# A change to a kernel

A Trainium2 kernel in raw Bass. Each change is traced through the code before it is run; then its result is given, and at the end why.

## The inputs

From the reference program:

~~~python
D_MODEL = 1024
BATCH = 1
SEQ = 256
DEPTH = 1
DEC_BATCH = 8
DEC_SEQ = 8
PAST_LEN = 2048
PAGE_SIZE = 128
GLA_HEADS = 4
GLA_DK = D_MODEL // 8
GLA_DV = D_MODEL // 4
GLA_KEY = GLA_HEADS * GLA_DK
GLA_VAL = GLA_HEADS * GLA_DV
GATE_RANK = 16
GATE_NORMALIZER = 16.0
GLA_CHUNK = 64
RMS_EPS = 1e-6
POOL_GROUPS = 4
POOL_WIDTH = D_MODEL // 2
POOL_GC = POOL_WIDTH // POOL_GROUPS
POOL_WINDOWS = (2, 4, 8, 16)
POOL_WMAX = 16
POOL_BUF = POOL_WMAX - 1
N_EXPERTS = 32
TOP_K = 4
D_FF = D_MODEL
SWIGLU_LIMIT = 7.0
GLU_ALPHA = 1.702
MOE_BLOCK = 128
LN_EPS = 1e-5
DEEPNORM_ALPHA = (2.0 * DEPTH) ** 0.25
DEEPNORM_BETA = (8.0 * DEPTH) ** -0.25
IN_SIZES = (GLA_KEY, GLA_KEY, GLA_VAL, GATE_RANK, GLA_VAL, POOL_WIDTH, D_MODEL, D_MODEL)
N_IN = sum(IN_SIZES)
kernel_name = 'gla_pool_gated_moe_deepnorm_step'
~~~

The reference program's inputs, by name, type and shape:

~~~text
x_prompt: float32 [1, 256, 1024]
x_sample: float32 [8, 8, 1024]
state_gla: float32 [1, 8, 4, 128, 256]
state_pool: float32 [1, 8, 15, 512]
w_in: float32 [1, 1024, 5648]
w_gk2: float32 [1, 16, 512]
b_gk: float32 [1, 512]
gla_norm_w: float32 [1, 256]
w_branch_gla: float32 [1, 1024, 1024]
w_pool_grp: float32 [1, 4, 128, 128]
pool_scale: float32 [1, 512]
w_branch_pool: float32 [1, 512, 1024]
b_gates: float32 [1, 2048]
w_out: float32 [1, 1024, 1024]
ln1_g: float32 [1, 1024]
ln1_b: float32 [1, 1024]
w_router: float32 [1, 1024, 32]
b_router: float32 [1, 32]
w_gu: float32 [1, 32, 1024, 2048]
b_gu: float32 [1, 32, 2048]
w_down: float32 [1, 32, 1024, 1024]
b_down: float32 [1, 32, 1024]
ln2_g: float32 [1, 1024]
ln2_b: float32 [1, 1024]
~~~

## The kernel

This version passes the check below. Parts that the changes do not touch are left out, as marked.

~~~python
from contextlib import ExitStack
import concourse.bass as bass
from concourse import mybir
D = 1024
KC = D // 128
NP, B, L = 256, 8, 8
NS = B * L
NT = NP + NS
HEADS, DK, DV = 4, 128, 256
C = 64
PBUF = 15
NE, TOPK = 32, 4
# ... lines 13 to 15 left out
ALPHA = 2.0 ** 0.25
LIMIT, GLU_ALPHA = 7.0, 1.702
RMS_EPS, LN_EPS = 1e-6, 1e-5
TILES = [(0, 128), (128, 128), (256, 64)]
# ... lines 20 to 34 left out
UNIT_NO = {u: n for n, u in enumerate(MIX_UNITS)}
# ... lines 36 to 39 left out
PRODUCTS = ([("k", i) for i in range(4)] + [("lr",)] + [("q", 0)]
# ... lines 41 to 52 left out
            + [("rk", 1), ("cnt",), ("gwt",)])
NO = {p: n for n, p in enumerate(PRODUCTS)}
# ... lines 55 to 63 left out
UNIT_SEQ = {unit_at(n): n for n in range(NE * EXP_UNITS)}
# ... lines 65 to 67 left out
for _name, _n in (("ident", 128), ("ones", 128), ("pmask", 128), ("smask", 64), ("upto", 128),
# ... lines 69 to 71 left out
def constants():
# ... lines 73 to 79 left out
    put("ident", p[:, None] == i)
# ... lines 81 to 133 left out
SLOT_T = 8376
WS = 8696
LOW1 = 8704
SG = 9728
# ... lines 138 to 150 left out
def build(nc, x_p, x_s, state_gla, state_pool, w_gk2, w_grp,
# ... lines 152 to 159 left out
    with ExitStack() as ctx:
# ... lines 161 to 168 left out
        ar = ctx.enter_context(nc.sbuf_tensor("arena", [128, ARENA], f32))
# ... lines 170 to 173 left out
        ps = [ctx.enter_context(nc.psum_tensor(f"bank{i}", [128, 512], f32)) for i in range(8)]
        def reg(at, n, *dims, p=128, p0=0):
            v = ar[p0:p0 + p, at:at + n]
            if len(dims) == 1:
                v = v.rearrange("p (a b) -> p a b", a=dims[0])
            if len(dims) == 2:
                v = v.rearrange("p (a b c) -> p a b c", a=dims[0], b=dims[1])
            return v
# ... lines 182 to 184 left out
        ident = cst("ident")
# ... lines 186 to 217 left out
        spb = reg(SP, 512, p=B * PBUF)
        wgrp = reg(SP + 512, 512, 4)
        wrt = reg(WRT, 256, KC)
        pool_out_p = ar[0:PBUF, SP + 1024:SP + 1536]
        pool_out_s = ar[0:NS, SS:SS + 512]
        ln1 = (reg(KR, D), reg(BB, D))
        ln2 = (reg(LN2, D), reg(LN2 + D, D))
        LN2_FREE = (NE - 1) * UP_UNITS + 1
        LATER_AT = SLOTS - EXP_UNITS
        wlr = reg(KE, KC * 16, KC)
        wgk2 = ar[0:16, KE + 128:KE + 640]
        lrt = ar[0:16, KE + 640:KE + 960]
        x_raw = x_alone[:, :].rearrange("p (c t) -> p c t", c=KC)
        bdn_rows = ar[0:3 * NE, BDR:BDR + D]
        bdn_parts = ar_r[0:3 * NE, RES:RES + D]
        gw3 = reg(SG, 9 * NE, 3, 3)
        gwt = ar_r[0:3 * NE, GWT:GWT + NT]
        bgu = reg(BGU, 512, 16)
        cols = reg(COLS, 26)
        dec = reg(DEC, 48, HEADS)
        brt = reg(BR, NE)
        y = reg(Y, 3 * D, 3)
        hrow = y
        h_parts = ([ar_r[:, HIGH_H + t * D:HIGH_H + (t + 1) * D] for t in range(3)],
                   [ar_r[:, at:at + D] for at in (LOW0, LOW1, LOW2)])
        xgt = reg(XGT, 2048, KC)
        onehot = ar_r[:, OH:OH + 768].rearrange("p (a t s) -> p a t s", a=2, t=3)
        ident_r = ar_r[:, IDR:IDR + 128]
        actt = reg(ACTT, 512, KC)
        g1 = reg(G1, 512, KC)
        u1 = reg(U1, 512, KC)
        sg = reg(SG, 512, KC)
# ... lines 250 to 252 left out
        slot_t = (ar_r[:, SLOT_T:SLOT_T + NT], ar_r[:, GWT:GWT + NT])
# ... lines 254 to 275 left out
        bank_full = [sem(f"bank{i}_full") for i in range(8)]
        bank_free = [sem(f"bank{i}_free") for i in range(8)]
# ... lines 278 to 332 left out
        soft4_done = sem("soft4_done")
        gwt_ready = sem("gwt_ready")
        lists_ready = sem("lists_ready")
        yb_full = sem("yb_full")
        yb_used = sem("yb_used")
# ... lines 338 to 347 left out
        ident_ready = sem("ident_ready")
        rows_zero = sem("rows_zero")
        bdn_high = sem("bdn_high")
        bdn_ready = sem("bdn_ready")
        gw_step = sem("gw_step")
# ... lines 353 to 362 left out
        gate_ready = sem("gate_ready")
        swish_ready = sem("swish_ready")
# ... lines 365 to 369 left out
        def full(name):
            n = NO[name]
            return bank_full[n % 8], n // 8 + 1
        def freed(name):
            return bank_free[NO[name] % 8]
        def bank(name):
            return ps[NO[name] % 8]
# ... lines 377 to 392 left out
        for n, (kind, i) in enumerate(MIX_UNITS[:NSPLIT - 2]):
# ... lines 394 to 428 left out
        ex = [ps[(i + EX0) % 8] for i in range(8)]
        block = ctx.enter_context(nc.Block())
        @block.sync
        def _(sp):
# ... lines 433 to 435 left out
            for n, (kind, i) in enumerate(MIX_UNITS):
# ... lines 437 to 465 left out
            first = UNIT_SEQ[(True, 3, 0)]
            for n in range(SLOTS, first):
                next_unit(n)
            with sp.Fori(0, (NE - 3) // PERIOD) as loop:
                m = sp.snap(loop)
                for n in range(first, first + PERIOD * EXP_UNITS):
# ... lines 472 to 493 left out
        def _(pool):
# ... lines 495 to 537 left out
            for t in range(2):
                pool.wait_ge(y_scaled, t + 1)
                for half in range(2):
                    part = y[:, t, half * 512:(half + 1) * 512]
# ... lines 542 to 544 left out
        def _(pe):
            mm = nc.tensor.matmul
            def claim(name):
                n = NO[name]
                if n >= 8:
                    pe.wait_ge(bank_free[n % 8], n // 8)
                return ps[n % 8]
# ... lines 552 to 554 left out
            def weights_times(kind, i, rhs, chunks=KC, per_unit=2, between=None):
# ... lines 556 to 559 left out
                f0 = (i % per_unit) * 128
# ... lines 561 to 636 left out
            for t, (t0, n) in enumerate(TILES):
                o = claim(("kt", t))
                for h in range(HEADS):
                    last = nc.tensor.transpose(o[0:n, h * 128:(h + 1) * 128], k[:, h, t0:t0 + n], ident)
                last.then_inc(full(("kt", t))[0], 1)
            for h in range(HEADS):
                outs = [claim(("o", h, vc)) for vc in range(2)]
                pe.wait_ge(ss_in[h], 16)
                def old_states(vc):
                    def one(b):
                        s0 = NP + b * L
                        mm(outs[vc][:, s0:s0 + L], ss_st[h % 2][:, b, vc * 128:(vc + 1) * 128],
                           q[:, h, s0:s0 + L], start=b == 0, stop=False, skip_group_check=True)
                    return one
                weights_times("g", 2 * h, xt, between=old_states(0))
# ... lines 652 to 654 left out
                for half in range(2):
                    o = claim(("kv", h, half))
                    for c2 in range(2):
                        p0 = half * C
                        last = mm(o[:, c2 * DV:(c2 + 1) * DV], klt[p0:p0 + C, c2, h * 128:(h + 1) * 128],
                                  v[p0:p0 + C, c2, h * DV:(h + 1) * DV], start=True, stop=True)
                    last.then_inc(full(("kv", h, half))[0], 1)
                weights_times("g", 2 * h + 1, xt, between=old_states(1))
# ... lines 663 to 665 left out
                for vc in range(2):
                    o = outs[vc]
                    f0 = h * DV + vc * 128
                    for t, (t0, n) in enumerate(TILES):
                        mm(o[:, t0:t0 + n], v[0:n, t, f0:f0 + 128], at_[0:n, t, h * n:(h + 1) * n],
                           start=False, stop=False, skip_group_check=True)
                    for c in range(1, NP // C):
                        last = mm(o[:, c * C:(c + 1) * C], sp_st[:, h % 2, c - 1, vc * 128:(vc + 1) * 128],
# ... lines 674 to 677 left out
                for i in range(4):
                    o = claim(("kvs", h, i))
                    for half in range(2):
                        last = mm(o[:, half * DV:(half + 1) * DV], klm[:, 2 * i + half, :],
# ... lines 682 to 686 left out
                o = claim(("rms", h))
                for vc in range(2):
                    last = mm(o[:, 0:NT], cst("ones"), sq[:, vc, :], start=vc == 0, stop=vc == 1)
# ... lines 690 to 696 left out
            o = claim(("pb",))
            for g in range(4):
                last = nc.tensor.transpose(o[:, g * 120:(g + 1) * 120], spb[:, g * 128:(g + 1) * 128],
                                           ident[0:120, 0:120])
            last.then_inc(full(("pb",))[0], 1)
            pe.wait_ge(u_ready, 4)
            o = claim(("up",))
            for g in range(4):
                last = nc.tensor.transpose(o[0:PBUF, g * 128:(g + 1) * 128], up_pad[:, g, NP:NP + PBUF], ident)
            last.then_inc(full(("up",))[0], 1)
            pe.wait_ge(po_ready, 1)
            o = claim(("us",))
            for g in range(4):
                last = nc.tensor.transpose(o[0:NS, g * 128:(g + 1) * 128], po[:, g, NP:NT], ident)
# ... lines 711 to 713 left out
            for g in range(4):
                pe.wait_ge(po_ready, g + 2)
                o = claim(("grp", g))
                mm(o[:, 0:NT], wgrp[:, g, :], po[:, g, :], start=True, stop=True).then_inc(full(("grp", g))[0], 1)
# ... lines 718 to 722 left out
            def turn_h(t, h_count):
                n = TILES[t][1]
                for half in range(2):
                    pe.wait_ge(h_ready, h_count + half)
                    o = claim(("ht", t, half))
                    for c in range(4):
                        f0 = (4 * half + c) * 128
                        last = nc.tensor.transpose(o[:, c * n:(c + 1) * n], hrow[0:n, t, f0:f0 + 128], ident[0:n, 0:n])
                    last.then_inc(full(("ht", t, half))[0], 1)
            def router(t, ht_count):
                t0, n = TILES[t]
                pe.wait_ge(ht_ready, ht_count)
                o = claim(("lg", t))
                for c in range(KC):
                    last = mm(o[0:n, 0:NE], ot[:, c, t0:t0 + n], wrt[:, c, :], start=c == 0, stop=c == KC - 1)
                last.then_inc(full(("lg", t))[0], 1)
            def ranks(t, mask_count):
                pe.wait_ge(mask_ready, mask_count)
                o = claim(("rk", t))
                before = ORDER[:ORDER.index(t)]
                for s in before:
                    n = TILES[s][1]
                    mm(o[:, 0:NE], cst("ones", p=n), msk[0:n, s, :], start=s == ORDER[0], stop=False)
                n = TILES[t][1]
                mm(o[:, 0:NE], cst("upto", p=n), msk[0:n, t, :], start=not before, stop=True)\
                    .then_inc(full(("rk", t))[0], 1)
            def released(i):
                n = (i + EX0) % 8
                pe.wait_ge(bank_free[n], LAST_USE[n])
            def first_gather(tiles, half, first):
                for c in range(4 * half, 4 * half + 4):
                    for t in tiles:
                        for a in range(2):
                            last = mm(ex[6 + half][:, (c % 4) * 128:(c % 4 + 1) * 128], h_parts[a][t][:, c * 128:(c + 1) * 128],
                                      onehot[:, 0, t, :], start=first and t == tiles[0] and a == 0 and c % 4 == 0,
                                      stop=not first and a == 1, skip_group_check=True)
                return last
            def keep_clock(n):
                for _ in range(n):
                    mm(spare[:, :], h_parts[0][0][:, 0:128], h_parts[0][0][:, 0:512], start=True, stop=True)
# ... lines 763 to 778 left out
            released(6)
            released(7)
# ... lines 781 to 785 left out
            spare = claim(("gwt",))
# ... lines 787 to 792 left out
            o = claim(("cnt",))
            for t, (t0, n) in enumerate(TILES):
                last = mm(o[0:1, 0:NE], cst("ones", p=n, n=1), msk[0:n, t, :], start=t == 0, stop=t == 2)
            last.then_inc(full(("cnt",))[0], 1)
            keep_clock(2)
            def gather_pair(pair):
                for c in range(KC):
                    for t in range(3):
                        for a in range(2):
                            last = mm(ex[6 + c // 4][:, (c % 4) * 128:(c % 4 + 1) * 128],
                                      h_parts[a][t][:, c * 128:(c + 1) * 128], onehot[:, pair, t, :],
                                      start=t == 0 and a == 0, stop=t == 2 and a == 1)
                    if c % 4 == 3:
                        last.then_inc(gathered, 1)
            def gather_four(half):
                for c in range(4):
                    f0 = (4 * half + c) * 128
                    for t in range(3):
                        for a in range(2):
                            last = mm(ex[6 + c // 2][:, (c % 2) * 256:(c % 2 + 1) * 256], h_parts[a][t][:, f0:f0 + 128],
                                      onehot[:, :, t, :], start=t == 0 and a == 0, stop=t == 2 and a == 1)
                last.then_inc(gathered, 1)
            def turn_slots(pair):
                for t, (t0, n) in enumerate(TILES):
                    mm(ex[5][:, t0:t0 + n], onehot[:, pair, t, :], ident_r[:, 0:n], start=True, stop=True)
                for t in range(3):
                    for a in range(2):
                        last = mm(ex[5][:, NT:NT + NE], onehot[:, pair, t, :], gw_parts[a][:, t, :],
                                  start=t == 0 and a == 0, stop=t == 2 and a == 1)
                last.then_inc(slots_turned, 1)
            def expert_up(where, block, gathers=None, between=()):
                for j in range(UP_UNITS):
# ... lines 825 to 829 left out
                    for c in range(2):
                        for i in range(2):
                            for side in range(2):
                                last = mm(ex[i][side * CAP:(side + 1) * CAP, :],
# ... lines 834 to 837 left out
                    if j % 2 and between:
                        between[j // 2]()
            def turn_up(idx):
                pe.wait_ge(hg_ready, idx + 1)
                for c in range(4):
                    nc.tensor.transpose(ex[2][:, c * 128:(c + 1) * 128], hg[:, c * 128:(c + 1) * 128], ident)
                pe.wait_ge(hu_ready, idx + 1)
                for c in range(4):
                    last = nc.tensor.transpose(ex[3][:, c * 128:(c + 1) * 128], hu[:, c * 128:(c + 1) * 128], ident)
                last.then_inc(turned, 1)
            def expert_down(idx, where, between=None):
                pe.wait_ge(act_ready, idx + 1)
                for j in range(DOWN_UNITS):
                    pos, landing = where(j)
                    pe.wait_ge(*landing)
                    w = slot_view(pos).rearrange("p (c n) -> p c n", c=4)
                    for c in range(4):
                        for side in range(2):
                            last = mm(ex[4][side * CAP:(side + 1) * CAP, :], actt[:, 4 * j + c, :],
                                      w[:, c, side * 512:(side + 1) * 512], start=j == 0 and c == 0,
                                      stop=j == DOWN_UNITS - 1 and c == 3)
                    last.then_inc(down_used, 1)
                    if j == 0 and between is not None:
                        between()
            def units(is_up, e, m=None):
                def where(j):
                    n = UNIT_SEQ[(is_up, e, j)]
                    return n % SLOTS, landed(n, m)
                return where
            def scatter(pair, of_quad, blocks, part):
                pe.wait_ge(res_ready, blocks)
                pe.wait_ge(slot_ready, pair + 1)
                for i in range(3 * part, 3 * part + 3):
                    t, half = i // 2, i % 2
                    t0 = (0, 128, NT - 128)[t]
                    if i >= 3:
                        pe.wait_ge(added, pair * 6 + i - 2)
                    for a in range(2):
# ... lines 876 to 894 stand in the diff
                pe.wait_ge(slot_ready, 2 * quad + 1)
                expert_down(e + 1, units(False, 4 * q + 1, m), between=lambda: turn_slots(1))
            def second_pair(q, m=None, last=False):
                quad = q if m is None else m + q
                e = 4 * quad + 2
                turn_up(e)
                pe.wait_ge(slot_ready, 2 * quad + 2)
                expert_up(units(True, 4 * q + 3, m), 3,
                          between=[lambda: scatter(2 * quad, 0, e, 0), lambda: scatter(2 * quad, 0, e, 1)])
                def gather_first():
                    pe.wait_ge(onehot_ready, quad + 3)
                    pe.wait_ge(added, 12 * quad + 6)
                    gather_four(0)
                if last:
                    pe.wait_ge(act_ready, e + 1)
                    turn_up(e + 1)
                    expert_down(e, units(False, 4 * q + 2, m))
                else:
                    expert_down(e, units(False, 4 * q + 2, m), between=gather_first)
                    pe.wait_ge(xgt_ready, 2 * quad + 5)
                    gather_four(1)
                    turn_up(e + 1)
                    expert_up(units(True, 4 * q + 4, m), 0, gathers=quad + 3)
                pe.wait_ge(res_ready, e + 1)
                expert_down(e + 1, units(False, 4 * q + 3, m))
            pe.wait_ge(onehot_ready, 1)
            pe.wait_ge(parts_ready, 3)
            for half in range(2):
                first_gather(ORDER[2:], half, False).then_inc(gathered, 1)
# ... lines 924 to 946 stand in the diff
                m = pe.snap(loop)
                first_pair(1, m)
                second_pair(1, m)
            first_pair(NE // PERIOD - 1)
            second_pair(NE // PERIOD - 1, last=True)
            scatter(NE // 2 - 1, 1, NE, 0)
            scatter(NE // 2 - 1, 1, NE, 1)
            pe.wait_ge(lists_ready, 1)
            count = pe.value_load(n_later[0:1, 0:1], min_val=0, max_val=RANKS)
            with pe.If(count > 0):
                with pe.Fori(0, count) as loop:
                    b = pe.snap(loop)
                    pe.wait_ge(added, b * 6 + 6 * (NE // 2))
                    pe.wait_ge(onehot_ready, b + NE // 4 + 2)
                    gather_pair(0)
                    turn_slots(0)
                    expert_up(lambda j: (LATER_AT + j, landed_later(LATER_AT + j, b)), 0, gathers=b + NE // 4 + 2)
                    turn_up(b + NE)
                    expert_down(b + NE, lambda j: (LATER_AT + UP_UNITS + j, landed_later(LATER_AT + UP_UNITS + j, b)))
                    scatter(b + NE // 2, 0, b + NE + 1, 0)
                    scatter(b + NE // 2, 0, b + NE + 1, 1)
        @block.scalar
        def _(act):
            A = nc.scalar.activation
            steps = [0]
            def link(ins):
                steps[0] += 1
                ins.then_inc(act_step, 1)
                act.wait_ge(act_step, steps[0])
# ... lines 976 to 993 left out
            for i in range(4):
                act.wait_ge(*full(("k", i)))
                A(k[:, i, :], bank(("k", i))[:, 0:NT], ACT.Copy).then_inc(freed(("k", i)), 1)
                high_after(("k", i))
            act.wait_ge(*full(("lr",)))
            A(lrt, bank(("lr",))[0:16, 0:NT], ACT.Copy).then_inc(lr_ready, 1)
            act.wait_ge(lr_ready, 1)
            act.sem_inc(freed(("lr",)), 1)
            for i in range(4):
                act.wait_ge(*full(("q", i)))
                A(q[:, i, :], bank(("q", i))[:, 0:NT], ACT.Copy, scale=float(DK) ** -0.5)\
                    .then_inc(freed(("q", i)), 1)
                high_after(("q", i))
            act.sem_inc(qk_in, 1)
            act.wait_ge(z_ready, 1)
            link(A(ee[:, :, :], ee[:, :, :], ACT.Exp, scale=-1.0))
# ... lines 1010 to 1012 left out
            def keep_v(j):
                for t, (t0, n) in enumerate(TILES):
                    act.wait_ge(*full(("v", j, t)))
                    A(v[0:n, t, j * 256:(j + 1) * 256], bank(("v", j, t))[128 - n:, 0:256], ACT.Copy)\
# ... lines 1017 to 1026 left out
            for t, (t0, n) in enumerate(TILES):
                act.wait_ge(*full(("kt", t)))
                A(klt[0:n, t, :], bank(("kt", t))[0:n, :], ACT.Copy).then_inc(klt_ready, 1)
            act.wait_ge(klt_ready, 3)
            for t in range(3):
                act.sem_inc(freed(("kt", t)), 1)
            for name in PRODUCTS[NO[("v", 0, 0)]:NO[("v", 3, 2)] + 1]:
                act.wait_ge(freed(name), NO[name] // 8 + 1)
            act.sem_inc(v_ready, 1)
            for h in range(HEADS):
                for i in (2 * h, 2 * h + 1):
                    act.wait_ge(*full(("g", i)))
                    A(gs[:, i, :], bank(("g", i))[:, 0:NT], ACT.Sigmoid).then_inc(sig_ready, 1)
# ... lines 1040 to 1042 left out
                for vc in range(2):
                    act.wait_ge(*full(("o", h, vc)))
                    A(sq[:, vc, :], bank(("o", h, vc))[:, 0:NT], ACT.Square).then_inc(sq_ready, 1)
                    A(ot[:, 2 * h + vc, :], bank(("o", h, vc))[:, 0:NT], ACT.Copy).then_inc(freed(("o", h, vc)), 1)
                for i in (2 * h, 2 * h + 1):
                    act.wait_ge(*full(("ga", i)))
                    A(ga[i], bank(("ga", i))[:, 0:NT], ACT.Sigmoid, bias=cols[:, i:i + 1])\
# ... lines 1050 to 1054 left out
                A(rms, bank(("rms", h))[:, 0:NT], ACT.Sqrt, bias=eps_rms, scale=1.0 / DV)\
                    .then_inc(freed(("rms", h)), 1)
            act.wait_ge(freed(("ga", 7)), NO[("ga", 7)] // 8 + 1)
            act.sem_inc(ga_ready, 1)
# ... lines 1059 to 1062 left out
            for i in range(4):
                act.wait_ge(*full(("u", i)))
                A(up_pad[:, i, PBUF:], bank(("u", i))[:, 0:NP], ACT.Copy)
                A(us_pad[:, i, :, PBUF:], bank(("u", i))[:, NP:NT].rearrange("p (b s) -> p b s", s=L), ACT.Copy)\
# ... lines 1067 to 1069 left out
            for i in range(4):
                act.sem_inc(freed(("u", i)), 1)
            for i in range(8):
                high_after(("ba", i))
            for name, dst, n in ((("up",), pool_out_p, PBUF), (("us",), pool_out_s, NS)):
                act.wait_ge(*full(name))
                A(dst, bank(name)[0:n, :], ACT.Copy).then_inc(pool_out_ready, 1)
            act.wait_ge(pool_out_ready, 2)
            for name in (("up",), ("us",)):
                act.sem_inc(freed(name), 1)
            def keep_gb(i):
                act.wait_ge(*full(("gb", i)))
                A(gb[:, i, :], bank(("gb", i))[:, 0:NT], ACT.Sigmoid, bias=cols[:, 8 + i:9 + i])\
# ... lines 1083 to 1086 left out
            for g in range(4):
                act.wait_ge(*full(("grp", g)))
                A(pg[0][:, g, :], bank(("grp", g))[:, 0:NT], ACT.Copy, scale=cols[:, 22 + g:23 + g])\
# ... lines 1090 to 1093 left out
            act.sem_inc(gb_ready, 1)
            def turned_h(t):
                t0, n = TILES[t]
                for half in range(2):
                    act.wait_ge(*full(("ht", t, half)))
                    A(ot[:, 4 * half:4 * half + 4, t0:t0 + n],
                      bank(("ht", t, half))[:, 0:4 * n].rearrange("p (c n) -> p c n", n=n), ACT.Copy)\
                        .then_inc(ht_ready, 1)
            for i, t in enumerate(ORDER):
                n = TILES[t][1]
# ... lines 1104 to 1107 left out
                for half in range(2):
                    act.sem_inc(freed(("ht", t, half)), 1)
            def keep_pair(pair, count):
                s0 = pair * 128
                for half in range(2):
                    act.wait_ge(gathered, 2 * count - 1 + half)
                    A(xgt[:, 4 * half:4 * half + 4, s0:s0 + 128], ex[6 + half][:, :].rearrange("p (c s) -> p c s", s=128),
                      ACT.Copy).then_inc(xgt_ready, 1)
            def keep_four(half, count):
                act.wait_ge(gathered, 2 * count - 1 + half)
                for i in range(2):
                    c0 = 4 * half + 2 * i
                    last = A(xgt[:, c0:c0 + 2, :], ex[6 + i][:, :].rearrange("p (c s) -> p c s", s=256), ACT.Copy)
                last.then_inc(xgt_ready, 1)
            def keep_slots(pair, count, experts):
                act.wait_ge(slots_turned, count)
                for half, e in enumerate(experts):
                    p0 = half * CAP
                    A(slot_w[p0:p0 + CAP, pair:pair + 1], ex[5][p0:p0 + CAP, ds(NT + e, 1)], ACT.Copy)
                A(slot_t[pair], ex[5][:, 0:NT], ACT.Copy).then_inc(slot_ready, 1)
            def keep_gate(idx):
# ... lines 1129 to 1131 left out
                A(hg, ex[0][:, :], ACT.Copy).then_inc(hg_ready, 1)
# ... lines 1133 to 1135 left out
            def keep_output(idx, pair, half, count):
# ... lines 1137 to 1139 left out
                for side in range(2):
                    last = A(res_parts[0][p0:p0 + CAP, side * 512:(side + 1) * 512],
                             ex[4][side * CAP:(side + 1) * CAP, :], ACT.Copy, scale=slot_w[p0:p0 + CAP, pair:pair + 1])
                last.then_inc(res_high, 1)
            def quad_of_blocks(quad, first=False, last=False):
                e = quad * 4
                swish(e)
                keep_gate(e + 1)
                keep_slots(0, quad * 2 + 1, (e, e + 1))
                keep_output(e, 0, 0, quad * 2 + 1)
                if first:
# ... lines 1151 to 1153 left out
                keep_slots(1, quad * 2 + 2, (e + 2, e + 3))
                keep_output(e + 1, 0, 1, quad * 2 + 1)
                swish(e + 2)
                keep_gate(e + 3)
                if last:
                    swish(e + 3)
                    keep_output(e + 2, 1, 0, quad * 2 + 2)
                else:
                    keep_four(0, quad + 3)
                    keep_output(e + 2, 1, 0, quad * 2 + 2)
                    keep_four(1, quad + 3)
                    swish(e + 3)
                    keep_gate(e + 4)
                keep_output(e + 3, 1, 1, quad * 2 + 2)
            for i, t in enumerate(ORDER):
                n = TILES[t][1]
# ... lines 1170 to 1173 left out
            A(bdn_parts, bdn_rows, ACT.Copy).then_inc(bdn_high, 1)
            keep_gate(0)
            quad_of_blocks(0, first=True)
            with act.Fori(1, NE // 4 - 1) as quad:
                quad_of_blocks(act.snap(quad))
# ... lines 1179 to 1197 left out
        def _(dve):
            V = nc.vector
            steps = [0]
            def link(ins):
                steps[0] += 1
                ins.then_inc(dve_step, 1)
                dve.wait_ge(dve_step, steps[0])
# ... lines 1205 to 1214 left out
            for i in range(4):
                dve.wait_ge(xt_high, i + 1)
                V.tensor_tensor(xt[1][:, 2 * i:2 * i + 2, :], x_raw[:, 2 * i:2 * i + 2, :], xt[0][:, 2 * i:2 * i + 2, :],
                                ALU.subtract).then_inc(xt_ready, 1)
# ... lines 1219 to 1221 left out
            V.tensor_tensor(wlr_parts[1].rearrange("p c (r n) -> p c r n", n=16),
                            wlr.unsqueeze(2).broadcast_to([128, KC, 8, 16]),
                            wlr_parts[0].rearrange("p c (r n) -> p c r n", n=16), ALU.subtract).then_inc(wlr_ready, 1)
# ... lines 1225 to 1236 left out
            V.scalar_tensor_tensor(ee[:, :, :], bb[:, :, :], -1.0, bb[:, :, :], ALU.mult, ALU.max).then_inc(z_ready, 1)
# ... lines 1238 to 1252 left out
            V.tensor_tensor(qe[:, :, :], qe[:, :, :], q[:, :, :], ALU.mult).then_inc(qk_ready, 1)
            V.tensor_tensor(ke[:, :, :], ke[:, :, :], k[:, :, :], ALU.mult).then_inc(qk_ready, 1)
            low_after(("v", 1, 2))
            V.tensor_tensor(q[:, :, :], q[:, :, :], eb[:, :, :], ALU.mult).then_inc(qk_ready, 1)
            V.tensor_tensor(k[:, :, :], k[:, :, :], bl[:, :, :], ALU.mult).then_inc(qk_ready, 1)
# ... lines 1258 to 1268 left out
            for t in range(3):
                dve.sem_inc(freed(("a", t)), 1)
# ... lines 1271 to 1278 left out
            for h in range(HEADS):
# ... lines 1280 to 1289 left out
                for c in range(4):
# ... lines 1291 to 1295 left out
                    else:
                        dve.wait_ge(sp_ready, 4 * h + c)
                        V.scalar_tensor_tensor(sp_st[:, h % 2, c, :], sp_st[:, h % 2, c - 1, :], dec[:, h, c:c + 1],
                                               src, ALU.mult, ALU.add).then_inc(sp_ready, 1)
                dve.wait_ge(sp_ready, 4 * h + 4)
                dve.sem_inc(freed(("kv", h, 0)), 1)
                dve.sem_inc(freed(("kv", h, 1)), 1)
                silu(2 * h + 1)
                dve.wait_ge(*full(("kvs", h, 3)))
                for b in range(B):
                    name = ("kvs", h, b // 2)
                    ins = V.scalar_tensor_tensor(ss_st[h % 2][:, b, :], ss_st[h % 2][:, b, :], dec[:, h, 4 + b:5 + b],
                                                 bank(name)[:, (b % 2) * DV:(b % 2 + 1) * DV], ALU.mult, ALU.add)
# ... lines 1309 to 1313 left out
                dve.sem_inc(ss_ready, 1)
# ... lines 1315 to 1317 left out
                link(V.reciprocal(rms, rms))
                for vc in range(2):
# ... lines 1320 to 1322 left out
                    last = V.scalar_tensor_tensor(ot[:, i, :], ot[:, i, :], cols[:, 20 + vc:21 + vc], rms,
                                                  ALU.mult, ALU.mult)
                link(last)
                V.tensor_tensor(ot[:, 2 * h:2 * h + 2, :], ot[:, 2 * h:2 * h + 2, :], gs[:, 2 * h:2 * h + 2, :],
                                ALU.mult).then_inc(ot_ready, 1)
            V.memset(up_pad[:, :, 0:PBUF], 0.0).then_inc(pads_zero, 1)
            for half in range(2):
                dve.wait_ge(o_high, half + 1)
                V.tensor_tensor(o_parts[1][:, 4 * half:4 * half + 4, :], ot[:, 4 * half:4 * half + 4, :],
                                o_parts[0][:, 4 * half:4 * half + 4, :], ALU.subtract).then_inc(o_split, 1)
# ... lines 1333 to 1339 left out
            for i in range(8):
                dve.wait_ge(*full(("ba", i)))
                V.tensor_tensor(ga[i], ga[i], bank(("ba", i))[:, 0:NT], ALU.mult)\
# ... lines 1343 to 1345 left out
            V.tensor_copy(us_pad[:, :, :, 0:PBUF].rearrange("p g b r -> p (g b) r"),
                          bank(("pb",))[:, 0:480].rearrange("p (g r) -> p g r", r=PBUF)).then_inc(freed(("pb",)), 1)
# ... lines 1348 to 1354 left out
            for g in range(4):
                cp, cs = up_pad[:, g, :], us_pad[:, g, :, :]
                lo = 0
                for s in range(g + 1):
# ... lines 1359 to 1361 left out
                    V.tensor_tensor(np_[:, lo:], cp[:, lo:], cp[:, lo - step:PBUF + NP - step], ALU.add)
                    link(V.tensor_tensor(ns_[:, :, lo:], cs[:, :, lo:], cs[:, :, lo - step:PBUF + L - step], ALU.add))
# ... lines 1364 to 1366 left out
                link(V.tensor_tensor(win[(g + 1) % 2][0][:, 0:16], cp[:, PBUF:PBUF + 16], ar[:, at:at + 16], ALU.mult))
                V.tensor_tensor(po[:, g, 0:16], win[(g + 1) % 2][0][:, 0:16], up_pad[:, g, PBUF:PBUF + 16], ALU.subtract)
                V.scalar_tensor_tensor(po[:, g, 16:NP], cp[:, PBUF + 16:], w, up_pad[:, g, PBUF + 16:], ALU.mult,
                                       ALU.subtract)
                V.scalar_tensor_tensor(po[:, g, NP:NT].rearrange("p (b s) -> p b s", s=L), cs[:, :, PBUF:], w,
                                       us_pad[:, g, :, PBUF:], ALU.mult, ALU.subtract).then_inc(po_ready, 1)
# ... lines 1373 to 1376 left out
            for g in range(4):
                dve.wait_ge(*full(("grp", g)))
                dve.wait_ge(pg_high, g + 1)
                V.scalar_tensor_tensor(pg[1][:, g, :], bank(("grp", g))[:, 0:NT], cols[:, 22 + g:23 + g], pg[0][:, g, :],
                                       ALU.mult, ALU.subtract).then_inc(pg_ready, 1)
            dve.wait_ge(pg_ready, 4)
            for g in range(4):
                dve.sem_inc(freed(("grp", g)), 1)
# ... lines 1385 to 1387 left out
            for i in range(8):
                dve.wait_ge(*full(("bb", i)))
                ins = V.tensor_tensor(gb[:, i, :], gb[:, i, :], bank(("bb", i))[:, 0:NT], ALU.mult)
                ins.then_inc(freed(("bb", i)), 1)
                dve.wait_ge(freed(("bb", i)), NO[("bb", i)] // 8 + 1)
                V.tensor_tensor(ga[i], ga[i], gb[:, i, :], ALU.add).then_inc(merged, 1)
# ... lines 1394 to 1398 left out
            def scaled(dst, n, scale, bias, done):
                for half in range(2):
                    d = dst[:, half * 512:(half + 1) * 512]
                    V.scalar_tensor_tensor(d, d, scale, bias[0:n, half * 512:(half + 1) * 512],
                                           ALU.mult, ALU.add).then_inc(done, 1)
            def centred(src, dst, n, count, gain, scale):
# ... lines 1405 to 1407 left out
                link(V.scalar_tensor_tensor(dst, src, mv[0:n, 0:1], gain[0:n], ALU.subtract, ALU.mult))
                dve.wait_ge(std_ready, count)
                return V.reciprocal(scale, scale)
            def route(i, t):
                n = TILES[t][1]
                dve.wait_ge(*full(("lg", t)))
                link(V.tensor_tensor(lg[0:n, t, :], bank(("lg", t))[0:n, 0:NE], brt[0:n], ALU.add))
                link(V.max(mx[0:n], lg[0:n, t, :]))
                V.max_index(top_idx[0:n, :], mx[0:n], lg[0:n, t, :]).then_inc(freed(("lg", t)), 1)
                dve.wait_ge(freed(("lg", t)), NO[("lg", t)] // 8 + 1)
                link(V.tensor_copy(idxf[0:n], top_idx[0:n, :]))
                link(V.tensor_tensor(oh[0:n, t, :, :], cst("iota32", p=n).unsqueeze(1).broadcast_to([n, TOPK, NE]),
                                     idxf[0:n, 0:TOPK].unsqueeze(2).broadcast_to([n, TOPK, NE]), ALU.is_equal))
                V.tensor_reduce(msk[0:n, t, :], oh[0:n, t, :, :].rearrange("p i e -> p e i"), mybir.AxisListType.X,
                                ALU.add).then_inc(mask_ready, 1)
                V.tensor_scalar(lg[0:n, t, 0:TOPK], mx[0:n, 0:TOPK], mx[0:n, 0:1], None, ALU.subtract)\
# ... lines 1424 to 1426 left out
            def first_onehot(t):
                n = TILES[t][1]
                dve.wait_ge(*full(("rk", t)))
                V.tensor_tensor(rank[:, t, 0:NE], bank(("rk", t))[:, 0:NE], msk[:, t, :], ALU.mult)\
# ... lines 1431 to 1436 left out
            def split_h(i, t):
                n = TILES[t][1]
                dve.wait_ge(h_ready, 2 * i + 2)
                V.tensor_copy(h_parts[0][t][0:n, :], hrow[0:n, t, :]).then_inc(parts_step, 1)
                dve.wait_ge(parts_step, i + 1)
                V.tensor_tensor(h_parts[1][t][0:n, :], hrow[0:n, t, :], h_parts[0][t][0:n, :], ALU.subtract)\
                    .then_inc(parts_ready, 1)
            V.tensor_copy(ident_r, ident).then_inc(ident_ready, 1)
            dve.wait_ge(merged, 8)
            for part in h_parts:
                last = V.memset(part[2][NS:, :].bitcast(f32), 0.0)
            last.then_inc(rows_zero, 1)
            dve.wait_ge(ln1_in, 32)
            for s in range(2):
                dve.wait_ge(*full(("outs", s)))
                for side in range(2):
                    j = 2 * s + side
                    part = xr[0:NS, 2, j * 256:(j + 1) * 256]
                    last = V.scalar_tensor_tensor(part, part, ALPHA, bank(("outs", s))[side * NS:(side + 1) * NS, 0:256],
                                                  ALU.mult, ALU.add)
# ... lines 1457 to 1459 left out
            link(centred(xr[0:NS, 2, :], hrow[0:NS, 2, :], NS, 1, ln1[0], rstd[0:NS]))
            scaled(hrow[0:NS, 2, :], NS, rstd[0:NS], ln1[1], h_ready)
            split_h(0, 2)
            for t in range(2):
                for j in range(4):
                    dve.wait_ge(*full(("out", j, t)))
                    part = xr[:, t, j * 256:(j + 1) * 256]
                    V.scalar_tensor_tensor(part, part, ALPHA, bank(("out", j, t))[:, 0:256], ALU.mult, ALU.add)\
# ... lines 1468 to 1481 left out
                link(centred(xr[:, t, :], hrow[:, t, :], 128, t + 2, ln1[0], rstd))
                scaled(hrow[:, t, :], 128, rstd, ln1[1], h_ready)
# ... lines 1484 to 1493 left out
            def keep_up(idx):
# ... lines 1495 to 1497 left out
                V.tensor_copy(hu, ex[1][:, :]).then_inc(hu_ready, 1)
            def gated(idx, e, base, actt_read=None):
                dve.wait_ge(turned, idx + 1)
                for i, dst in ((0, g1), (1, u1)):
                    bias = bgu[:, 8 * i:8 * i + 8, ds(e, 1)].rearrange("p (h c) a -> p h c a", h=2)
                    V.tensor_tensor(dst.rearrange("p (h c) s -> p h c s", h=2),
                                    ex[2 + i][:, :].rearrange("p (c h s) -> p h c s", h=2, s=CAP),
                                    bias.broadcast_to([128, 2, 4, CAP]), ALU.add).then_inc(blk, 1)
# ... lines 1506 to 1511 left out
                V.scalar_tensor_tensor(u1[:, :, :], u1[:, :, :], 1.0, g1[:, :, :], ALU.add, ALU.mult).then_inc(blk, 1)
# ... lines 1513 to 1516 left out
                V.tensor_tensor(actt[:, :, :], u1[:, :, :], sg[:, :, :], ALU.mult).then_inc(act_ready, 1)
            def add_pieces(pair, part):
                for i in range(3 * part, 3 * part + 3):
                    t, half = i // 2, i % 2
                    n = TILES[t][1]
                    dve.wait_ge(pieces, pair * 6 + i + 1)
                    piece = y[0:n, t, half * 512:(half + 1) * 512]
                    V.tensor_tensor(piece, piece, ex[5 + i % 3][128 - n:, :], ALU.add).then_inc(added, 1)
            def low_output(idx, pair, half):
                dve.wait_ge(res_high, idx + 1)
                p0 = half * CAP
                for side in range(2):
                    f0 = side * 512
                    last = V.scalar_tensor_tensor(res_parts[1][p0:p0 + CAP, f0:f0 + 512], ex[4][side * CAP:(side + 1) * CAP, :],
# ... lines 1531 to 1543 stand in the diff
                keep_up(e + 2)
                low_output(e + 1, 0, 1)
                gated(e + 2, e + 2, e * 4 + 8)
                if not last:
                    dve.wait_ge(slots_turned, quad * 2 + 2)
                    make_onehot(e + 4, 0)
                    make_onehot(e + 6, 1).then_inc(onehot_ready, 1)
                add_pieces(quad * 2, 0)
                keep_up(e + 3)
                add_pieces(quad * 2, 1)
                if not last:
                    low_output(e + 2, 1, 0)
# ... lines 1556 to 1561 left out
            for p in range(1, PASSES):
                last = V.tensor_scalar(rank[:, :, p * NE:(p + 1) * NE], rank[:, :, 0:NE], -float(CAP * p), None, ALU.add)
            link(last)
            dve.wait_ge(soft4_ready, 3)
            for t, (t0, n) in enumerate(TILES):
                last = V.reduce_sum(rsum[0:n, t:t + 1], sm[0:n, t, :], mybir.AxisListType.X)
            link(last)
            for t, (t0, n) in enumerate(TILES):
                last = V.reciprocal(rsum[0:n, t:t + 1], rsum[0:n, t:t + 1])
            link(last)
            for t, (t0, n) in enumerate(TILES):
                last = V.tensor_scalar(sm[0:n, t, :], sm[0:n, t, :], rsum[0:n, t:t + 1], None, ALU.mult)
            link(last)
            for t, (t0, n) in enumerate(TILES):
                last = V.tensor_tensor(oh[0:n, t, :, :], oh[0:n, t, :, :],
                                       sm[0:n, t, :].unsqueeze(2).broadcast_to([n, TOPK, NE]), ALU.mult)
            link(last)
            for t, (t0, n) in enumerate(TILES):
                last = V.tensor_reduce(gw[0:n, t, :], oh[0:n, t, :, :].rearrange("p i e -> p e i"),
                                       mybir.AxisListType.X, ALU.add)
            link(last)
            for t, (t0, n) in enumerate(TILES):
                last = V.tensor_copy(gw3[0:n, t, :, :], gw[0:n, t, :].unsqueeze(1).broadcast_to([n, 3, NE]))
            last.then_inc(soft4_done, 1)
            for t, (t0, n) in enumerate(TILES):
                last = V.tensor_copy(gw_parts[0][0:n, t, :], gw[0:n, t, :])
            for part in gw_parts:
                last = V.memset(part[NS:, 2, :].bitcast(f32), 0.0)
            last.then_inc(gw_step, 1)
            dve.wait_ge(gw_step, 1)
            for t, (t0, n) in enumerate(TILES):
                last = V.tensor_tensor(gw_parts[1][0:n, t, :], gw[0:n, t, :], gw_parts[0][0:n, t, :], ALU.subtract)
            last.then_inc(gw_step, 1)
            dve.wait_ge(bdn_high, 1)
            V.tensor_tensor(bdn_parts[NE:2 * NE, :], bdn_rows[NE:2 * NE, :], bdn_parts[NE:2 * NE, :], ALU.subtract)\
                .then_inc(bdn_ready, 1)
            dve.wait_ge(*full(("cnt",)))
            dve.wait_ge(late_in, 16 * (4 + B))
            cnt4 = bank(("cnt",))[0:1, 0:NE].unsqueeze(1).broadcast_to([1, PASSES - 1, NE])
            link(V.tensor_tensor(found[:, 0:NID].rearrange("p (a e) -> p a e", e=NE), cnt4,
                                 lists[:, NID:2 * NID].rearrange("p (a e) -> p a e", e=NE), ALU.is_gt))
            link(V.reduce_sum(low[:, 0:1], found[:, 0:NID], mybir.AxisListType.X))
            V.tensor_copy(n_later[0:1, 0:1], low[:, 0:1])
            link(V.tensor_tensor(found[:, 0:NID], found[:, 0:NID], lists[:, 0:NID], ALU.mult))
            for r in range(RANKS // 8):
                src = found[:, (r % 2) * NID:(r % 2 + 1) * NID]
                dst = found[:, (1 - r % 2) * NID:(2 - r % 2) * NID]
                link(V.max(top24[:, 8 * r:8 * r + 8], src))
                if r < RANKS // 8 - 1:
                    link(V.match_replace(dst, top24[:, 8 * r:8 * r + 8], src, 0.0))
            link(V.tensor_copy(later[0:1, 0, :], top24))
# ... lines 1613 to 1631 stand in the diff
            quad_of_blocks(NE // 4 - 1, last=True)
            add_pieces(NE // 2 - 1, 0)
            add_pieces(NE // 2 - 1, 1)
            count = dve.value_load(n_later[0:1, 0:1], min_val=0, max_val=RANKS)
            with dve.If(count > 0):
                dve.wait_ge(slots_turned, NE // 2)
                V.memset(onehot[:, 0, :, CAP:].bitcast(f32), 0.0)
                for part in res_parts:
                    V.memset(part[CAP:, :].bitcast(f32), 0.0)
                with dve.Fori(0, count) as loop:
                    b = dve.snap(loop)
                    col = dve.value_load(later[0:1, 0, ds(b, 1)], min_val=0, max_val=NE * PASSES - 1)
# ... lines 1644 to 1653 left out
            for t, (t0, n) in enumerate(TILES):
# ... lines 1655 to 1659 left out
                else:
                    link(last)
# ... lines 1662 to 1665 left out
def laid_out(given):
# ... lines 1667 to 1673 left out
    units = []
    for kind, i in MIX_UNITS:
        if kind in COL0:
            units.append(w_in[:, COL0[kind] + 256 * i:COL0[kind] + 256 * (i + 1)])
        elif kind == "bb":
            units.append(a["w_branch_pool"][0][:, 512 * i:512 * (i + 1)])
        else:
            units.append((a["w_branch_gla"] if kind == "ba" else a["w_out"])[0][:, 256 * i:256 * (i + 1)])
    a["w_mix"] = np.stack([chunks(u) for u in units])
# ... lines 1683 to 1691 left out
def kernel(**inputs):
# ... lines 1693 to 1703 left out
    for i, shape in enumerate(OUTPUTS):
# ... lines 1705 to 1708 left out
~~~

## The check

Each version is built for the chip and then run in the instruction-level simulator with its race detector on. The run must end, and the outputs must be finite and agree with the reference within bounds. A version can fail by a data race, a semaphore race, a deadlock, NaN or inf, wrong values, a read of memory that it has not written, or a refusal by the build. The simulator fills memory that was never written with NaN and refuses most reads of bytes that still belong to an earlier tile. The race detector takes semaphore waits and drains, with what follows from them, as order. Queue order serves between TensorE's matmuls and transposes, except in the row-tile case below; on another engine it does not order a compute instruction's write after an earlier compute instruction's read, whatever the distance. It also counts as data races, when nothing orders them, two engines on one PSUM bank and 32-partition quadrant, reads included; two matmuls from different row tiles of one tiling mode into one bank and quadrant; and two Pool instructions in which different Q7 cores both read or both write the same 16 partitions, the cores being counted from each operand's start partition. A wait on an engine's compute instruction covers its earlier compute instructions. Most reads of SBUF or PSUM bytes last written under another tensor's name are refused, padding included.

## Change 1, to the kernel above

~~~diff
--- before.py
+++ after.py
@@ -876,19 +876,42 @@
                         last = mm(ex[5 + i % 3][:, :], slot_t[of_quad][:, t0:t0 + 128],
                                   res_parts[a][:, half * 512:(half + 1) * 512], start=a == 0, stop=a == 1)
                     last.then_inc(pieces, 1)
+            def turn_weights():
+                pe.wait_ge(soft4_done, 1)
+                o = claim(("gwt",))
+                for t, (t0, n) in enumerate(TILES):
+                    last = nc.tensor.transpose(o[0:3 * NE, t0:t0 + n], gw3[0:n, t, :, :].rearrange("p a e -> p (a e)"),
+                                               ident[0:n, 0:n])
+                last.then_inc(full(("gwt",))[0], 1)
+            def down_bias(part):
+                if part == 0:
+                    released(5)
+                    pe.wait_ge(gwt_ready, 1)
+                    pe.wait_ge(bdn_ready, 1)
+                for i in range(3 * part, 3 * part + 3):
+                    t0 = (0, 128, NT - 128)[i // 2]
+                    f0 = i % 2 * 512
+                    if i >= 3:
+                        pe.wait_ge(yb_used, i - 2)
+                    mm(ex[5 + i % 3][:, :], gwt[:, t0:t0 + 128], bdn_parts[:, f0:f0 + 512],
+                       start=True, stop=True).then_inc(yb_full, 1)
             def first_pair(q, m=None, first=False):
                 quad = q if m is None else m + q
                 e = 4 * quad
                 turn_up(e)
                 expert_up(units(True, 4 * q + 1, m), 1,
-                          between=() if first else [lambda: scatter(2 * quad - 1, 1, e, 0), lambda: scatter(2 * quad - 1, 1, e, 1)])
+                          between=[turn_weights, lambda: down_bias(0)] if first else [lambda: scatter(2 * quad - 1, 1, e, 0), lambda: scatter(2 * quad - 1, 1, e, 1)])
                 if first:
+                    expert_down(e, units(False, 4 * q, m), between=lambda: down_bias(1))
+                    pe.wait_ge(yb_used, 6)
+                    pe.wait_ge(ident_ready, 1)
+                    pe.wait_ge(gw_step, 2)
+                    turn_slots(0)
                     pe.wait_ge(onehot_ready, 2)
+                    gather_pair(1)
                 else:
                     pe.wait_ge(added, 12 * quad - 2)
-                expert_down(e, units(False, 4 * q, m), between=lambda: turn_slots(0))
-                if first:
-                    gather_pair(1)
+                    expert_down(e, units(False, 4 * q, m), between=lambda: turn_slots(0))
                 turn_up(e + 1)
                 expert_up(units(True, 4 * q + 2, m), 2, gathers=2 if first else None)
                 pe.wait_ge(res_ready, e + 1)
@@ -924,23 +947,9 @@
             released(0)
             released(1)
             expert_up(units(True, 0), 0, gathers=1)
-            pe.wait_ge(soft4_done, 1)
-            o = claim(("gwt",))
-            for t, (t0, n) in enumerate(TILES):
-                last = nc.tensor.transpose(o[0:3 * NE, t0:t0 + n], gw3[0:n, t, :, :].rearrange("p a e -> p (a e)"), ident[0:n, 0:n])
-            last.then_inc(full(("gwt",))[0], 1)
-            for i in range(2, 6):
-                released(i)
-            pe.wait_ge(gwt_ready, 1)
-            pe.wait_ge(bdn_ready, 1)
-            for t in range(3):
-                t0 = (0, 128, NT - 128)[t]
-                for i in range(2):
-                    mm(ex[2 + 2 * t + i][:, :], gwt[:, t0:t0 + 128], bdn_parts[:, i * 512:(i + 1) * 512],
-                       start=True, stop=True).then_inc(yb_full, 1)
-            pe.wait_ge(yb_used, 6)
-            pe.wait_ge(ident_ready, 1)
-            pe.wait_ge(gw_step, 2)
+            released(2)
+            released(3)
+            released(4)
             first_pair(0, first=True)
             second_pair(0)
             with pe.Fori(0, NE // PERIOD - 2) as loop:
@@ -1531,13 +1540,31 @@
                                                   slot_w[p0:p0 + CAP, pair:pair + 1], res_parts[0][p0:p0 + CAP, f0:f0 + 512],
                                                   ALU.mult, ALU.subtract)
                 last.then_inc(res_ready, 1)
+            def keep_weights():
+                dve.wait_ge(*full(("gwt",)))
+                link(V.tensor_copy(gwt, bank(("gwt",))[0:3 * NE, 0:NT]))
+                V.tensor_tensor(gwt[2 * NE:, :], bank(("gwt",))[2 * NE:3 * NE, 0:NT], gwt[2 * NE:, :], ALU.subtract)\
+                    .then_inc(gwt_ready, 1)
+                dve.wait_ge(gwt_ready, 1)
+                dve.sem_inc(freed(("gwt",)), 1)
+            def start_output():
+                for i in range(6):
+                    t, f0 = i // 2, i % 2 * 512
+                    n = TILES[t][1]
+                    dve.wait_ge(yb_full, i + 1)
+                    V.scalar_tensor_tensor(y[0:n, t, f0:f0 + 512], hrow[0:n, t, f0:f0 + 512], ALPHA,
+                                           ex[5 + i % 3][128 - n:, :], ALU.mult, ALU.add).then_inc(yb_used, 1)
             def quad_of_blocks(quad, first=False, last=False):
                 e = quad * 4
                 gated(e, e, e * 4)
-                if not first:
+                if first:
+                    keep_weights()
+                else:
                     add_pieces(quad * 2 - 1, 0)
                 keep_up(e + 1)
-                if not first:
+                if first:
+                    start_output()
+                else:
                     add_pieces(quad * 2 - 1, 1)
                 low_output(e, 0, 0)
                 gated(e + 1, e + 1, e * 4 + 4)
@@ -1613,19 +1640,8 @@
             V.tensor_scalar(later[0:1, 1, :], later[0:1, 0, :], NE - 1, None, ALU.bitwise_and).then_inc(lists_ready, 1)
             dve.wait_ge(lists_ready, 1)
             dve.sem_inc(freed(("cnt",)), 1)
-            dve.wait_ge(*full(("gwt",)))
-            link(V.tensor_copy(gwt, bank(("gwt",))[0:3 * NE, 0:NT]))
-            V.tensor_tensor(gwt[2 * NE:, :], bank(("gwt",))[2 * NE:3 * NE, 0:NT], gwt[2 * NE:, :], ALU.subtract)\
-                .then_inc(gwt_ready, 1)
-            dve.wait_ge(gwt_ready, 1)
-            dve.sem_inc(freed(("gwt",)), 1)
             make_onehot(2, 1).then_inc(onehot_ready, 1)
             keep_up(0)
-            for t, (t0, n) in enumerate(TILES):
-                for i in range(2):
-                    dve.wait_ge(yb_full, 2 * t + i + 1)
-                    V.scalar_tensor_tensor(y[0:n, t, i * 512:(i + 1) * 512], hrow[0:n, t, i * 512:(i + 1) * 512], ALPHA,
-                                           ex[2 + 2 * t + i][128 - n:, :], ALU.mult, ALU.add).then_inc(yb_used, 1)
             quad_of_blocks(0, first=True)
             with dve.Fori(1, NE // 4 - 1) as quad:
                 quad_of_blocks(dve.snap(quad))
~~~

### Trace

1. Hunks in order.
 - PE helpers: new `turn_weights` (reads `gw3`, writes the `("gwt",)` bank) and `down_bias(part)` (reads `gwt` and `bdn_parts`, writes `ex[5..7]`; `yb_used`, `yb_full`). `first_pair(0)` runs them between the matmuls of expert 1's up product and expert 0's down product; `turn_slots(0)` and `gather_pair(1)` move after `yb_used` 6.
 - PE main: the old transposes, the six bias matmuls on `ex[2..7]` and their waits go; `released(2..4)` stay.
 - DVE: new `keep_weights` and `start_output`. In `quad_of_blocks(0)`, `keep_weights` follows `gated(0)` and `start_output` follows `keep_up(1)`.
 - DVE main: the old blocks, which stood before `quad_of_blocks(0, first=True)`, go.

2. Banks of the new placement. `released(5)` now stands inside `down_bias(0)`, behind `turn_weights`, while `released(2)`, `(3)` and `(4)` precede `first_pair`. Products get consecutive banks, so cnt and gwt are neighbours. EX0 is left out; the placement fits cnt on `ex[4]` and gwt on `ex[5]`. cnt is freed by DVE after `lists_ready`, before `keep_up(0)`, and that DVE stretch waits for nothing PE issues after `released(4)`. On that reading gwt is freed by `keep_weights`, which needs only the transposes. No cycle shows here.

3. Can the new interleaving deadlock? PE runs `turn_up(0)`, then expert 1's up matmuls with `turn_weights` at j=1 and `down_bias(0)` at j=3, if UP_UNITS is 4 (its line is left out). DVE runs `gated(0)`, which waits `turned` >= 1 and the ScalarE product in `sg`, then `keep_weights`. `down_bias(0)` waits `gwt_ready` 1, given by `keep_weights`. The pieces i=0, 1, 2 have no `yb_used` wait. `expert_down(0)` waits `act_ready` 1, given by `gated(0)`. `down_bias(1)` waits `yb_used` 1, 2, 3; `start_output` gives them after `keep_up(1)`, whose source is the finished up product. The two queues advance.

4. Bank reuse in `down_bias`: i=0..2 use `ex[5]`, `ex[6]`, `ex[7]`; i=3..5 the same again. At i=3, `pe.wait_ge(yb_used, i - 2)` waits 1, the increment attached to the read of piece 0; i=4 waits 2, i=5 waits 3. Reads precede rewrites. `turn_slots(0)` into `ex[5]` and `gather_pair(1)` into `ex[6]`, `ex[7]` follow `pe.wait_ge(yb_used, 6)`. Pair 0's gathered data in `ex[6]`, `ex[7]` is copied out by ScalarE under `xgt_ready`; expert 0's up call carries `gathers=1`, but its wait stands in left-out lines 825 to 829.

5. Open accumulation groups: at j=1 the groups of expert 1 are open in `ex[0]` and `ex[1]`; the transposes and bias products start groups in `ex[5..7]`. The Trainium skill's PSUM page confines the `first_mm` clear to the one bank written, so the open sums survive. `expert_down(0)` is open in `ex[4]` while `down_bias(1)` writes `ex[5..7]`; separate again.

6. `bdn_parts` lies at RES, and `res_parts` presumably too. ScalarE's `keep_output(0)` writes `res_parts[0]` after expert 0's down product, whose later matmuls follow `down_bias(1)` on PE; TensorE matmuls complete in program order. `low_output(0)` follows `res_high`. This overlap is ordered, assuming the left-out wait of `keep_output` is on that product, which its read of `ex[4]` requires.

7. `gwt` lies at GWT, as does `slot_t[1]`. ScalarE fills `slot_t[1]` in `keep_slots(1, ...)` after `slots_turned` 2, from `turn_slots(1)` issued inside `expert_down(1)`, well behind the bias matmuls. Ordered too.

8. Now `gw3`. `gw3 = reg(SG, 9 * NE, 3, 3)` covers arena columns 9728 to 10016. `sg = reg(SG, 512, KC)` covers 9728 to 10240 of the same arena. So the source of the transposes is the first 288 columns of the sigmoid buffer of the gated step. Who writes `sg` first, and is that after the transposes?

9. The old order: PE transposed `gw3`, DVE copied it into `gwt`, PE made the biases, DVE consumed `yb_full`, and only then did DVE enter `gated(0)`. `turn_up(0)` also followed the transposes on PE, so `turned` 1 covered them. Any write of `sg` depending on `gated(0)` came after the last read of `gw3`.

10. The new order on PE: `turn_up(e)` ends with `last.then_inc(turned, 1)`, then the up matmuls j=0 and j=1, then `turn_weights` with its transposes reading `gw3`. `turned` 1 comes before them and covers none of them. On DVE, `dve.wait_ge(turned, idx + 1)` is met with 1; `gated(0)` fills `g1` and `u1` with increments of `blk`. `V.tensor_tensor(actt[:, :, :], u1[:, :, :], sg[:, :, :], ALU.mult)` then needs `sg` for block 0. ScalarE's `quad_of_blocks(0)` begins with `swish(e)`, the activation half of that exchange (`swish_ready` exists). Its body is left out, but the product needs a fresh `sg` before `act_ready` 1, so somebody writes it within `gated(0)`.

11. Could that write wait on the transposes unseen? The signals of the transposes are the `full(("gwt",))` increment and then `gwt_ready`. The printed wait for the former is in `keep_weights`, placed after `gated(0)` returns. The diff adds no wait on the ScalarE side, and the left-out lines belong to the generic per-block functions, where the old order needed none. `expert_down(0)` waits `act_ready` 1, but that is after the transposes in PE order and orders the other direction not at all.

12. Could the read be first by dependence instead? `soft4_done` orders DVE's write of `gw3` before PE's read, nothing more. The up matmuls of j=0 and j=1 also wait for weights to land, so the transposes may run well after ScalarE has replaced the columns. Whichever comes first, the write of `sg` and the read through `gw3` have no semaphore between them: a write against a read of the same SBUF bytes on two engines. If ScalarE wins, `gwt` receives sigmoids and the output values go wrong as well, but the unordered pair is reported by the detector whatever the timing.

13. Other new reads: `gw_parts` is guarded by `gw_step` 2 before `turn_slots(0)`, `ident_r` by `ident_ready`, the second pair's `onehot` by `onehot_ready` 2, with `make_onehot(2, 1)` still ahead of `keep_up(0)`. `start_output` reads one PSUM input and writes `y`, the same bytes as `hrow`, element by element in place; the first `add_pieces` comes later on DVE. These stand.

14. Weighing: no cycle and no illegal operand was found. The certain fault is the lost order between the `gw3` transposes and the first write of `sg`, since `gated(0)` now starts on a `turned` that precedes the transposes. Wrong values may accompany it, depending on the schedule; the race exists on every schedule. The forecast is that the race detector reports a data race on the arena at columns 9728 to 10016, between TensorE reading and ScalarE writing.

Verdict before the run: it fails with a data race (chance of passing: 5 in 100).

### Result

The version failed with a data race.

~~~text
RaceCondition: Single-core race (core 0)
READ(arena) without proper synchronization with prior op WRITE(arena) which is Activation instruction #168, but this READ is only synchronized with Activation instructions through #167.
Prior Instruction I-4524 : ACT Activation wait:S[gate_ready]>=1 out=[dt.float32@arena_set+9728:[[28056, 128], [1, 512]]] in=[dt.float32@arena_set+7864:[[28056, 128], [1, 512]], 0, 1.702, 0] func=ActivationFunctionType.Sigmoid  update:S[swish_ready]++1
Current Instruction I-2761 :  PE Matmult wait:S[bank5_free]>=17 out=[dt.float32@bank5_set:[[512, 96], [1, 128]]] in=[dt.float32@arena_set+26624:[[28056, 128], [1, 128]], dt.float32@arena_set+9728:[[28056, 128], [1, 96]]] start_tensor_calc=True stop_tensor_calc=True is_transpose=True tile_size=(128, 128) tile_position=(0, 0) 
~~~

## Trying a fix

Steps 10 and 12 found it: ACT I-4524 writes `sg` at 9728 after `gate_ready` 1, and PE transpose I-2761 reads those columns as `gw3`. Calling `keep_weights` before `gated(0)` puts its wait for the transposes ahead of `gate_ready`; `turn_weights` can stay interleaved.

~~~diff
--- before.py
+++ after.py
@@ -1557,8 +1557,8 @@
             def quad_of_blocks(quad, first=False, last=False):
                 e = quad * 4
-                gated(e, e, e * 4)
                 if first:
                     keep_weights()
-                else:
+                gated(e, e, e * 4)
+                if not first:
                     add_pieces(quad * 2 - 1, 0)
                 keep_up(e + 1)
~~~

DVE now waits for the gwt bank's full count before raising `gate_ready`, so the sigmoid write follows the last transpose. PE reaches the transposes without `act_ready` 1, since `expert_down(0)` comes later, so no cycle appears; `down_bias(0)` still gets `gwt_ready`. No count changes. The remaining risk is another overlap in left-out addresses, hidden by the first race, touching `gwt`, `bdn_parts` or the moved bias reads. Chance of passing: 85 in 100.

The patched version passed the check.

The run confirms that the earlier wait orders the pair for the check; on a chip the patched version was not run. It cures the fault. That `gate_ready` is raised inside `gated` was a guess at left-out lines. Given up is the overlap of `gated(0)` with expert 1's first up matmuls and the transposes. Another place to mend, untried, is to move the call of `turn_weights` before `turn_up(0)`.

## Why change 1 failed

The rule comes from the message and the Trainium skill's big-picture page: engines are ordered only by semaphores, so a wait protects a read only if the count it takes follows that read. Before the change `turned` 1 stood behind the transposes on PE, and DVE had consumed `("gwt",)` before `gated(0)`. A chip is harmed too: sigmoids can enter `gwt` (values not run).

The trace in hindsight. Steps 8 to 12 decided it and hold. The message confirms the writer that step 10 inferred from the left-out `swish`, and lists the write as the prior operation, so in that run ScalarE came first, as step 12 allowed. Step 2 (placement of cnt and gwt, EX0 left out), step 3 (the value of `UP_UNITS`), step 4 (the left-out `gathers` wait) and step 6 (`res_parts` at RES, the wait in `keep_output`) rested on unprinted lines. The patched version keeps the change's order on PE and moves only `keep_weights` on DVE; its pass settles for the check, in that order, the doubts about deadlock, bank reuse, `bdn_parts` and `gwt` that steps 2 to 7 closed.

To carry over. When a read is moved later on one engine's queue, look up every other name laid over the same arena columns, and check that the semaphore which releases their next writer is still incremented after the moved read, or that another wait puts the writer behind it.
